# A change to a kernel

A Trainium2 kernel in Tile for eight cores. Each change is traced through the code before it is run; then its result is given, and at the end why.

## The inputs

From the reference program:

~~~python
D_MODEL = 1024
BATCH = 1
SEQ = 1024
DEPTH = 2
CHUNK = 64
N_MIXERS = 2
N_S5 = (DEPTH + 1) // 2
N_GLA = DEPTH // 2
S5_GROUP = 16
S5_GROUPS = D_MODEL // S5_GROUP
S5_STATE = 64
DT_MIN = 1e-3
DT_MAX = 1e-1
GLA_HEADS = 4
GLA_QK = D_MODEL // 2
GLA_DK = GLA_QK // GLA_HEADS
GLA_DV = D_MODEL // GLA_HEADS
GLA_GATE_RANK = 16
GLA_GATE_TAU = 16.0
GLA_IN = 2 * GLA_QK + D_MODEL + GLA_GATE_RANK + D_MODEL
D_FF = 4 * D_MODEL
EPS = 1e-6
kernel_name = "chunk_causal_s5_gla_hybrid"
~~~

The reference program's inputs, by name, type and shape, before any split over the cores:

~~~text
x: bfloat16 [1, 1024, 1024]
c: bfloat16 [1, 1024]
w_ada: bfloat16 [2, 1024, 6144]
b_ada: bfloat16 [2, 6144]
norm_mix: bfloat16 [2, 1024]
norm_mlp: bfloat16 [2, 1024]
s5_a_re: bfloat16 [1, 64, 64]
s5_a_im: bfloat16 [1, 64, 64]
s5_log_dt: bfloat16 [1, 64]
s5_b_re: bfloat16 [1, 64, 64, 16]
s5_b_im: bfloat16 [1, 64, 64, 16]
s5_c_re: bfloat16 [1, 64, 16, 64]
s5_c_im: bfloat16 [1, 64, 16, 64]
s5_d: bfloat16 [1, 1024]
s5_w_glu: bfloat16 [1, 1024, 2048]
gla_w_in: bfloat16 [1, 1024, 3088]
gla_w_gate2: bfloat16 [1, 16, 512]
gla_b_gate: bfloat16 [1, 512]
gla_g_norm: bfloat16 [1, 1024]
gla_w_out: bfloat16 [1, 1024, 1024]
w_ff1: bfloat16 [2, 1024, 4096]
w_ff2: bfloat16 [2, 4096, 1024]
norm_final: bfloat16 [1024]
~~~

## The kernel

This version passes the check below. Parts that the changes do not touch are left out, as marked.

~~~python
import math
from contextlib import ExitStack
import numpy as np
import concourse.bass as bass
import concourse.tile as tile
from concourse import mybir
from concourse.libnrt import PhysicalAddress
from concourse.replica_groups import get_dma_mask_from_physical, logical_to_physical_core_id
from concourse.kernels.custom_comms.mesh import tile_mesh_allgather_device, tile_mesh_alltoall_device
_R8 = ("core_a", "core_b", "hbm")
ALL = [list(range(8))]
BF = mybir.dt.bfloat16
F32 = mybir.dt.float32
ACT = mybir.ActivationFunctionType
OP = mybir.AluOpType
# ... lines 16 to 30 left out
def _route(arm, a, b):
    base = arm.logical - arm.logical % 8
    pa = logical_to_physical_core_id(base + a, arm.node_id_4)
    pb = logical_to_physical_core_id(base + b, arm.node_id_4)
    return PhysicalAddress.from_phys(pb, node_id=arm.node_id_4), get_dma_mask_from_physical(pa, pb)
def _const_tables():
# ... lines 37 to 52 left out
    cst = np.concatenate(
        [ident, rep, maskg, np.tile(pw, (128, 1)), np.tile(cidx, (128, 1)), mc, ms], axis=1
    ).astype(np.float32)
    seg = np.zeros((128, 128), np.float32)
    for j in range(8):
        for r in range(j + 1, 8):
            for c in range(16):
                seg[j * 16 + c, r * 16 + c] = 1.0
    seg = np.concatenate([seg, seg.T], axis=1).astype(np.float32)
    pm = np.zeros((8, 8), np.float32)
    for p in range(8):
        pm[p, p] = 1.0
    return cst, pm, seg
def kernel(tc: tile.TileContext, ins: dict, outs: list) -> None:
    nc = tc.nc
    cst_np, pm_np, seg_np = _const_tables()
    CW = cst_np.shape[1]
    cst_d = nc.inline_tensor(cst_np, name="cst_table")
    seg_d = nc.inline_tensor(seg_np, name="seg_table")
    pm_d = nc.inline_tensor(pm_np, name="pm_table")
    out = outs[0]
    with (
        tc.sbuf_pool(name="wp", bufs=1) as wp,
        tc.sbuf_pool(name="sb", bufs=1) as sb,
# ... lines 77 to 82 stand in the diff
            return wp.tile([128, 4096], BF, name="wchunk", tag="W", bufs=12)
        def PA(name="pa"):
# ... lines 85 to 91 stand in the diff
            keep = name in KEEP or (name[:2] in ("A_", "rv", "ss", "rs") and name not in ("rsx", "ssx", "rsx1", "sst"))
            return (sb if keep else phase[0]).tile(shape, dt, name=name, tag=tag or name, bufs=bufs)
        x = ins["x"]
        xv = x.rearrange("b (c s) d -> c (b s) d", s=8)
        cst = T([128, CW], F32, "cst")
# ... lines 97 to 103 left out
        xtb = T([128, 1024], BF, "xtb")
        pmb = T([128, 8], F32, "pmb")
        bre = ins["s5_b_re"][0].rearrange("g p h -> p g h")
        bim = ins["s5_b_im"][0].rearrange("g p h -> p g h")
        def dup(a):
            return a.unsqueeze(1).broadcast_to([8, 2, 64])
        nc.scalar.dma_start(arow[:, 0], dup(ins["s5_a_re"][0]))
        nc.sync.dma_start(prow1[0:8, :], ins["c"].rearrange("a (k p) -> (a k) p", p=128))
        nc.scalar.dma_start(arow[:, 1], dup(ins["s5_a_im"][0]))
        nc.sync.dma_start(prow1[8:9, :], ins["s5_d"][0:1, :])
        nc.scalar.dma_start(dtb[:], ins["s5_log_dt"][0:1, :].broadcast_to([128, 8]))
        nc.sync.dma_start(cst[:], cst_d[:, :])
        nc.scalar.dma_start(Craw[:, 0, :], ins["s5_c_re"][0].rearrange("g h p -> (g h) p"))
        nc.sync.dma_start(BB[0:64, 0], bre)
        nc.scalar.dma_start(Craw[:, 1, :], ins["s5_c_im"][0].rearrange("g h p -> (g h) p"))
# ... lines 119 to 121 left out
        nc.sync.dma_start(xtb[:], x[0, bass.ds(pid * 128, 128), :])
        ident32 = cst[:, 0:128]
        rep32 = cst[:, 128:256]
        maskg = cst[:, 256:264]
        pw = cst[:, 264:280]
        cidx = cst[:, 280:408]
        maskc = cst[:, 408:424]
        masks = cst[:, 424:432]
        big_dmas = []
        def sync_dep(d, on, why):
            tc.add_manual_dep(
                d.ins, on.ins.name,
# ... lines 134 to 136 left out
        def big_dma(dst, src, hold=None):
            half = dst.shape[1] // 2
            for sl in (slice(0, half), slice(half, 2 * half)):
                d = nc.sync.dma_start(dst[:, sl], src[:, sl])
                if hold is not None:
                    sync_dep(d, hold, "a message goes first")
                    hold = None
                if len(big_dmas) >= 3:
# ... lines 145 to 161 stand in the diff
            big_dma(
                t[:].rearrange("p (ko c) -> p ko c", ko=8),
                w2d[:, c0 : c0 + 512].rearrange("(ko p) c -> p ko c", p=128),
                hold,
            )
            return t[:].rearrange("p (ko c) -> p ko c", ko=8)
        def load_rows(w2d, r0):
            t = W()
            big_dma(
                t[:].rearrange("p (ko c) -> p ko c", ko=4),
                w2d[r0 : r0 + 512, :].rearrange("(ko p) c -> p ko c", p=128),
            )
            return t[:].rearrange("p (ko c) -> p ko c", ko=4)
        nfb = T([128, 1024], BF, "nfb")
# ... lines 176 to 188 stand in the diff
        nc.vector.memset(halfpi[:], math.pi / 2)
        half = T([128, 1], F32, "half")
        nc.vector.memset(half[:], 0.5)
        E = T([128, 8, 15, 16], BF, "E")
        zc = T([128, 8, 129], BF, "zc")
        zs = T([128, 8, 129], BF, "zs")
        nc.vector.memset(E[:, :, 8:15, :], 0.0)
        nc.vector.memset(zc[:, :, 0:1], 0.0)
        nc.vector.memset(zs[:, :, 0:1], 0.0)
        nc.gpsimd.dma_start(prow2[0:16, :], ins["norm_mix"].rearrange("a (k p) -> (a k) p", p=128))
        for l in range(2):
            nc.gpsimd.dma_start(
                prow2[44 + 6 * l : 50 + 6 * l, :],
                ins["b_ada"][l, bass.ds(pid * 768, 768)].rearrange("(k p) -> k p", p=128),
            )
        nc.gpsimd.dma_start(pmb[:], pm_d[bass.ds(pid, 1), :].broadcast_to([128, 8]))
        nc.gpsimd.dma_start(prow2[16:32, :], ins["norm_mlp"].rearrange("a (k p) -> (a k) p", p=128))
        nc.gpsimd.dma_start(prow2[32:40, :], ins["gla_g_norm"].rearrange("a (k p) -> (a k) p", p=128))
        nc.gpsimd.dma_start(prow2[40:44, :], ins["gla_b_gate"].rearrange("a (k p) -> (a k) p", p=128))
        identb = T([128, 128], BF, "identb")
        nc.vector.tensor_copy(identb[:], ident32)
        junkA = T([128, 1024], BF, "junkA")
        def rstd_of(dst, parts, width):
            v = T([128, width], F32, "rv", bufs=2)
            if len(parts) == 2:
                nc.gpsimd.tensor_scalar(v[:], parts[0], parts[1], EPS, OP.add, OP.add)
# ... lines 215 to 246 left out
        pv1 = T([128, 9], F32, "pv1")
# ... lines 248 to 268 left out
        ctn = T(gc, F32, "ctn")
# ... lines 270 to 279 left out
        csb = T([128, 8, 2], BF, "csb")
# ... lines 281 to 283 left out
        crn = T(gc, F32, "crn")
        ctr = T(gc, F32, "ctr")
# ... lines 286 to 289 left out
        ptt = PT("prowT_ps")
        nc.tensor.transpose(ptt[:, 8:64], prow2[:], identb[0:56, 0:56])
        CC = T([128, 3, 8, 16], BF, "CC")
# ... lines 293 to 297 left out
        Lr = T(g16, F32, "Lr")
        nc.vector.tensor_tensor(Lr[:], mag[:], pcos[:], OP.mult)
        Li = T(g16, F32, "Li")
        nc.vector.tensor_tensor(Li[:], mag[:], psin[:], OP.mult)
        fm = T([128, 3, 8], F32, "fm")
        nc.vector.tensor_scalar(
            fm[:, 0:3:2, :], Lr[:, :, 8].unsqueeze(1).broadcast_to([128, 2, 8]), -1.0, None, OP.add
        )
        nc.vector.tensor_copy(fm[:, 1, :], Li[:, :, 8])
# ... lines 307 to 309 left out
        nc.vector.tensor_tensor(f1[:], fm[:, 0:2], iv[:, 1:2, :].broadcast_to([128, 2, 8]), OP.mult)
        nc.vector.tensor_tensor(f2[:], fm[:, 1:3], iv[:, 2:4, :], OP.mult)
        nc.vector.tensor_tensor(ff[:], f1[:], f2[:], OP.add)
# ... lines 313 to 315 left out
        nc.vector.tensor_tensor(Bb[:], BB[:, 0:2], ff[:, 0].unsqueeze(1).unsqueeze(3).broadcast_to(b2), OP.mult)
        nc.vector.tensor_tensor(bt[:], BB[:, 1:3], ff[:, 1].unsqueeze(1).unsqueeze(3).broadcast_to(b2), OP.mult)
        nc.vector.tensor_tensor(Bb[:], Bb[:], bt[:], OP.add)
        V = T([128, 8, 8, 16], BF, "V")
        Wm = T([128, 8, 8, 16], BF, "Wm")
        hb = [128, 4, 8, 16]
        def outer(eng, L, p0, M_, hf, name):
            gs = slice(hf * 4, hf * 4 + 4)
            o = T(hb, BF, name, bufs=2)
            eng.tensor_tensor(
                o[:], L[:, gs, p0 : p0 + 8].unsqueeze(3).broadcast_to(hb), M_[:, gs, :].unsqueeze(2).broadcast_to(hb), OP.mult
            )
# ... lines 328 to 354 stand in the diff
                for ko in range(8):
                    wt = wada[l * 2 + ko // 4][:, 0:3072].rearrange("p (ko c) -> p ko c", ko=4)
                    nc.tensor.matmul(
                        pmod[:, 2 * b : 2 * b + 2],
                        wt[:, ko % 4, b * 128 : b * 128 + 128],
                        csb[:, ko, :],
                        start=(ko == 0),
                        stop=(ko == 7),
                    )
            return pmod
        pte = PT("e_ps")
        ptev = pte[:].rearrange("p (g c) -> p g c", g=8)
        ETt = T([128, 8, 192], BF, "ETt")
        pmod = mod_gemv(0)
# ... lines 369 to 389 stand in the diff
            if s % 4 == 3:
                nc.scalar.mul(xn[:, :, s, :], xos, rsx[:, s : s + 1])
            else:
                nc.vector.tensor_scalar(xn[:, :, s, :], xos, rsx[:, s : s + 1], None, OP.mult)
        sinT = T(gc, BF, "sinT")
        nc.scalar.activation(sinT[:], ctr[:], ACT.Sin, scale=TWO_PI)
# ... lines 396 to 402 stand in the diff
                for t in range(8):
                    o = gg * 128 + t * 16
                    nc.tensor.matmul(
                        pm[:, o : o + 16],
                        E[:, g, 7 - t : 15 - t, :].rearrange("p j h -> p (j h)"),
                        Cn[:, g, :],
# ... lines 409 to 415 stand in the diff
        def usrc(g):
# ... lines 417 to 431 stand in the diff
        mv = mods[:].rearrange("p l r b -> p l (r b)")
        def vec(l, v):
            return mv[:, l, v * 8 : v * 8 + 8]
        Asc = {}
        def make_scales(l):
            for nm, v, base in (("mix", 1, 8), ("mlp", 4, 24)):
                a = T([128, 8], F32, "A_%s%d" % (nm, l))
                nc.vector.scalar_tensor_tensor(
# ... lines 440 to 445 stand in the diff
            own[:], pmo[:, 0:16].rearrange("p (v k) -> p v k", v=2), pmb[:].unsqueeze(1).broadcast_to([128, 2, 8]), OP.mult
        )
        nc.vector.tensor_reduce(osel[:], own[:], mybir.AxisListType.X, OP.add)
        nc.vector.scalar_tensor_tensor(ownv[:, 0:1], osel[:, 1:2], 1.0, nown[:], OP.add, OP.mult)
        nc.vector.tensor_copy(ownv[:, 1:2], osel[:, 0:1])
        dia = T([128, 3, 8], F32, "dia")
        d3 = [128, 3, 8]
        nc.vector.tensor_tensor(
            dia[:], maskg.unsqueeze(1).broadcast_to(d3), ownv[:].unsqueeze(2).broadcast_to(d3), OP.mult
# ... lines 455 to 460 stand in the diff
        nc.gpsimd.tensor_tensor(
            Dd[:], ident32.unsqueeze(1).broadcast_to(gc), gsd[:, 2, :].unsqueeze(2).broadcast_to(gc), OP.mult
        )
        for g in range(8):
            if g % 2 == 0:
                nc.vector.tensor_scalar(u[:, g, :], usrc(g), gsd[:, 0, g : g + 1], gsd[:, 1, g : g + 1], OP.mult, OP.add)
            else:
# ... lines 468 to 474 stand in the diff
        zt = T([128, 8, 8, 16], BF, "zt")
        pws = []
        for hf in range(2):
            pw1, pw2 = PA("w_ps"), PA("w2_ps")
            pws.append((pw1, pw2))
            for gg in range(4):
                g = hf * 4 + gg
# ... lines 482 to 487 stand in the diff
            nc.vector.tensor_tensor(zin[:, gs, :], p1, cosT[:, gs, :], OP.mult)
            nc.vector.tensor_tensor(zi2[:, gs, :], p2, sinT[:, gs, :], OP.mult)
            nc.vector.tensor_tensor(zin[:, gs, :], zin[:, gs, :], zi2[:, gs, :], OP.add)
        def scan_out(hf, eng):
            gs = slice(hf * 4, hf * 4 + 4)
            for g in range(hf * 4, hf * 4 + 4):
                nc.vector.tensor_tensor_scan(
                    z[:, g, :], mag[:, g, 15:16].broadcast_to([128, 128]), zin[:, g, :], 0.0, OP.mult, OP.add
                )
            eng.tensor_tensor(zc[:, gs, 1:129], z[:, gs, :], cosT[:, gs, :], OP.mult)
            eng.tensor_tensor(zs[:, gs, 1:129], z[:, gs, :], sinT[:, gs, :], OP.mult)
        def y_out(hf):
            py = PA("y_ps")
            for gg in range(4):
                g = hf * 4 + gg
# ... lines 503 to 505 left out
                nc.tensor.matmul(o, zc[:, g, 0:128], V[:, g].rearrange("p t h -> p (t h)"), start=False, stop=False)
                nc.tensor.matmul(o, zs[:, g, 0:128], Wm[:, g].rearrange("p t h -> p (t h)"), start=False, stop=True)
            return nc.scalar.activation(
                zt[:, :, hf * 4 : hf * 4 + 4, :].rearrange("p t g h -> p g t h"),
                py[:].rearrange("p (g t h) -> p g t h", g=4, t=8),
                ACT.Gelu_apprx_tanh,
            )
        rotate_in(0)
        scan_out(0, nc.gpsimd)
        y_out(0)
        rotate_in(1)
# ... lines 517 to 526 stand in the diff
        pmt1 = PA("modT_ps")
# ... lines 528 to 535 stand in the diff
        h4 = [128, 4, 128]
        smask = T(h4, F32, "smask")
        nc.gpsimd.memset(smask[:], 1.0)
        nc.gpsimd.memset(smask[:, :, 0:1], 0.0)
        gbuf = T([128, 8192], BF, "gbuf", tag="oa")
        gcur = [0]
        def carve(shape, name):
            n = int(np.prod(shape[1:]))
            v = gbuf[:, gcur[0] : gcur[0] + n]
            gcur[0] += n
            if len(shape) == 3:
                v = v.rearrange("p (a b) -> p a b", a=shape[1])
            elif len(shape) == 4:
                v = v.rearrange("p (a b c) -> p a b c", a=shape[1], b=shape[2])
            return v
        scT = carve([128, 4, 128], "scT")
# ... lines 552 to 576 stand in the diff
            for t in range(4):
                o = (hf * 4 + t) * 128
                nc.tensor.transpose(ptz[:, t * 128 : t * 128 + 128], zr[:, o : o + 128], identb[:])
            zsrc = ptz[:, 0:512].rearrange("p (t r c) -> p r c t", t=4, r=8)
            zdst = zT[:, :, :, hf * 4 : hf * 4 + 4]
            if hf == 0:
                nc.vector.tensor_copy(zdst, zsrc)
            else:
                nc.scalar.copy(zdst, zsrc)
        PIECES = ((0, 512), (512, 256), (768, 256))
        xr = T([128, 1024], F32, "xr")
        wglu = ins["s5_w_glu"][0]
        zk = [zT[:, k].rearrange("p c t -> p (c t)") for k in range(8)]
        ssq = T([128, 4], F32, "ssq", bufs=2)
        def square_piece(i, ss):
            o, w = PIECES[i]
            nc.scalar.activation(
                junkA[:, o : o + w], xr[:, o : o + w], ACT.Square, scale=1.0 / 32.0, accum_out=ss[:, i : i + 1]
            )
        def glu_out(i, sg, pvl):
# ... lines 597 to 606 stand in the diff
                nc.tensor.matmul(pgt[:], zk[k], wg[:, k, :], start=(k == 0), stop=(k == 7))
            th = T([128, 512], F32, "glu_th", tag="f0", bufs=2)
# ... lines 609 to 615 stand in the diff
                    nc.tensor.matmul(pvl[:], zk[k], wv[:, k, :], start=(k == 0), stop=(k == 7))
# ... lines 617 to 622 stand in the diff
                    pvl = PA("glu_v")
                    for k in range(8):
# ... lines 625 to 635 stand in the diff
            rs = T([128, 1], F32, "rs_row", bufs=2)
            nc.vector.tensor_scalar(s01[:], ss[:, 0:1], ss[:, 1:2], EPS, OP.add, OP.add)
            nc.vector.tensor_tensor(v[:], ss[:, 2:3], s01[:], OP.add)
# ... lines 639 to 648 stand in the diff
            nc.scalar.mul(hn2[:], xr[:, 640:1024], rs[:])
            pts = [PT("h_ps"), PT("h_ps2")]
            for k in range(8):
                hk = hn[:, k * 128 : k * 128 + 128] if k < 5 else hn2[:, k * 128 - 640 : k * 128 - 512]
                nc.tensor.transpose(pts[k // 5][:, k * 128 : k * 128 + 128], hk, identb[:])
            hT = T([128, 8, 128], BF, "hT", bufs=2)
            A = Asc[nm, l]
            sh = vec(l, vsh)
            for k in range(8):
                src = pts[k // 5][:, k * 128 : k * 128 + 128]
                if k < 5:
# ... lines 660 to 665 stand in the diff
            tt = T([128, 512], F32, "res_t", tag="f2", bufs=2)
# ... lines 667 to 674 stand in the diff
            for m in range(8):
                w1c = load_cols(w1, m * 512, holds.get(m))
                pa = PA("ff1")
                for mi in range(4):
                    for i, ko in enumerate(KO):
                        nc.tensor.matmul(
# ... lines 681 to 688 stand in the diff
                    aT[:, m * 4 : m * 4 + 4, :].rearrange("p a b -> p (a b)"), rl[:], rl[:], OP.mult
                )
            py = [PA("ff2")[:, 0:w] for _, w in PIECES]
            w2c = [load_rows(w2, kc * 512) for kc in range(8)]
            def mm(kk, i):
                o, w = PIECES[i]
                nc.tensor.matmul(
                    py[i], aT[:, kk, :], w2c[kk // 4][:, kk % 4, o : o + w], start=(kk == 0), stop=(kk == 31)
                )
            for kk in range(24):
                for i in range(3):
                    mm(kk, i)
            ss2 = T([128, 4], F32, "ssq", bufs=2)
            for i in range(3):
                for kk in range(24, 32):
# ... lines 704 to 717 stand in the diff
        glrT = T([16, 128], BF, "glrT")
        nc.vector.tensor_copy(glrT[:], pgl[0:16, 0:128])
        def heads_T(p, w, heads):
            for h in heads:
                for ko in range(8):
                    nc.tensor.matmul(
                        p[:, h * 128 : h * 128 + 128], w[:, ko, h * 128 : h * 128 + 128], hT[:, ko, :],
                        start=(ko == 0), stop=(ko == 7),
                    )
        def tok_proj(p, c0, hold=None):
            w = load_cols(win, c0, hold)
            for ko in range(8):
                nc.tensor.matmul(p[:], hT[:, ko, :], w[:, ko, :], start=(ko == 0), stop=(ko == 7))
        wk = load_cols(win, 512)
        pk = PA("k_ps")
        pga = ps.tile([128, 512], F32, name="gate_pre", tag="T", bufs=2)
        for h in range(4):
            nc.tensor.matmul(pga[:, h * 128 : h * 128 + 128], wg2[:, h * 128 : h * 128 + 128], glrT[:], start=True, stop=True)
        zg = T(h4, F32, "zg", tag="f0", bufs=2)
        nc.vector.tensor_tensor(
            zg[:], pga[:].rearrange("p (h t) -> p h t", h=4), pv[:, 48:52].unsqueeze(2).broadcast_to(h4), OP.add
        )
        za = T(h4, F32, "za", tag="f1", bufs=2)
        zb = T(h4, F32, "zb", tag="f2", bufs=2)
        nc.scalar.activation(za[:], zg[:], ACT.Tanh, scale=0.5)
        nc.vector.scalar_tensor_tensor(zb[:], za[:], -1.0, za[:], OP.mult, OP.max)
        lnv = T(h4, F32, "lnv", tag="f1", bufs=2)
# ... lines 745 to 747 left out
        gcs = T(h4, F32, "gcs", tag="f0", bufs=2)
        nc.vector.tensor_tensor_scan(
            gcs[:].rearrange("p h t -> p (h t)"), smask[:].rearrange("p h t -> p (h t)"),
            la[:].rearrange("p h t -> p (h t)"), 0.0, OP.mult, OP.add,
        )
        kx = T(h4, F32, "kx", tag="f1", bufs=2)
        nc.vector.tensor_tensor(kx[:], gcs[:, :, 127:128].broadcast_to(h4), gcs[:], OP.subtract)
# ... lines 755 to 757 left out
        nc.scalar.activation(kd[:], kx[:], ACT.Exp, scale=1.0 / 16.0)
        kx0 = T([128, 4, 64], F32, "kx0")
        nc.vector.tensor_tensor(kx0[:], gcs[:, :, 63:64].broadcast_to([128, 4, 64]), gcs[:, :, 0:64], OP.subtract)
        gtr = T([128, 4], F32, "gtr")
        tile_mesh_alltoall_device(tc, gtr[:], gtm[:], "R (S c) f -> S (R c) f", replica_groups=ALL, stream="decay")
        heads_T(pk, wk, range(4))
        vb = carve([128, 1024], "vb")
        pvv = [PA("v_ps") for _ in range(2)]
        for n in range(2):
            tok_proj(pvv[n], 1024 + n * 512)
        nc.scalar.copy(vb[:, 0:512], pvv[0][:])
        pk4 = pk[:].rearrange("p (h t) -> p h t", h=4)
        kT2 = carve(h4, "kT2")
        nc.vector.tensor_tensor(kT2[:], pk4, kd[:], OP.mult)
        nc.scalar.copy(vb[:, 512:1024], pvv[1][:])
        kd0 = T([128, 4, 64], BF, "kd0")
        nc.scalar.activation(kd0[:], kx0[:], ACT.Exp, scale=1.0 / 16.0)
# ... lines 775 to 786 stand in the diff
        for h in range(4):
            nc.tensor.matmul(
                pkv[h // 2][:, (h % 2) * 256 : (h % 2) * 256 + 256], ktok[:, h, :], vb[:, h * 256 : h * 256 + 256],
                start=True, stop=True,
            )
        pdg = PA("dg_ps")
        nc.tensor.matmul(pdg[:], segT, xg[:].rearrange("p h t -> p (h t)"), start=True, stop=True)
        pq = PA("q_ps")
        heads_T(pq, load_cols(win, 0), range(4))
        nc.scalar.copy(kvm[:, 0:512], pkv[0][:])
# ... lines 797 to 800 left out
        tile_mesh_alltoall_device(tc, kvr[:], kvm[:], "R (S c) f -> S (R c) f", replica_groups=ALL)
        wx = T(h4, BF, "wx")
        nc.scalar.activation(wx[:].rearrange("p h t -> p (h t)"), pdg[:], ACT.Exp, scale=1.0 / 16.0)
        nc.vector.tensor_tensor(wx[:], wx[:], segb[:].unsqueeze(1).broadcast_to(h4), OP.mult)
        nc.scalar.mul(qT[:].rearrange("p h t -> p (h t)"), pq[:], 128.0 ** -0.5)
        dd = T([128, 4, 2], F32, "dd")
        nc.scalar.activation(dd[:], gcs[:, :, 63:128:64], ACT.Exp, scale=1.0 / 16.0)
        srg = carve([128, 1024], "srg")
        ths = []
        def r_out(n, prr):
            th = T([128, 512], F32, "glu_th", tag="f0", bufs=2)
            nc.scalar.activation(th[:], prr[:], ACT.Tanh, scale=0.5)
            nc.vector.scalar_tensor_tensor(th[:], th[:], 1.0, prr[:], OP.add, OP.mult)
# ... lines 814 to 854 left out
        for h in (0, 1, 2, 3):
            nc.scalar.activation(
                junkA[:, 0:256], pos[h][:, 0:256], ACT.Square, scale=1.0 / 16.0, accum_out=ss4[:, h : h + 1]
# ... lines 858 to 862 left out
        ogT = T([128, 8, 128], BF, "hT", tag="hT", bufs=2)
        wout = ins["gla_w_out"][0]
        wos = [load_cols(wout, 0), load_cols(wout, 512)]
        pyo = [PA("wout_ps")[:, 0:w] for _, w in PIECES]
        for hp in range(2):
# ... lines 868 to 870 left out
            for k in range(4 * hp, 4 * hp + 4):
                nc.tensor.transpose(pto[:, (k % 4) * 128 : (k % 4) * 128 + 128], og[:, k * 128 : k * 128 + 128], identb[:])
            dst = ogT[:, 4 * hp : 4 * hp + 4, :].rearrange("p k t -> p (k t)")
            nc.scalar.copy(dst, pto[:, 0:512])
        ssq = T([128, 4], F32, "ssq", bufs=2)
        for i, (o, w) in enumerate(PIECES):
            oo = o % 512
            for k in range(8):
                nc.tensor.matmul(pyo[i], ogT[:, k, :], wos[o // 512][:, k, oo : oo + w], start=(k == 0), stop=(k == 7))
            residual_piece(pyo[i], i, gates[1, 2], ssq)
        ssq = mlp(1, ssq, None, {2: kv_out, 3: st_out})
# ... lines 882 to 904 stand in the diff
~~~

## The check

Each version is built for the chip and then run in the instruction-level simulator with its race detector on. The run must end, and the outputs must be finite and agree with the reference within bounds. A version can fail by a data race, a semaphore race, a deadlock, NaN or inf, wrong values, a read of memory that it has not written, or a refusal by the build. The simulator fills memory that was never written with NaN and refuses most reads of bytes that still belong to an earlier tile. Tile gives a tile its slot at its first write; tiles of one tag take their slots in the order in which the code first writes them, while other ready work may be reordered; a deadlock over slots is found when the kernel is built. The race detector takes semaphore waits and drains, with what follows from them, as order. Queue order serves between TensorE's matmuls and transposes, except in the row-tile case below; on another engine it does not order a compute instruction's write after an earlier compute instruction's read, whatever the distance. It also counts as data races, when nothing orders them, two engines on one PSUM bank and 32-partition quadrant, reads included; two matmuls from different row tiles of one tiling mode into one bank and quadrant; and two Pool instructions in which different Q7 cores both read or both write the same 16 partitions, the cores being counted from each operand's start partition. A wait on an engine's compute instruction covers its earlier compute instructions. Most reads of SBUF or PSUM bytes last written under another tensor's name are refused, padding included.

## Change 1, to the kernel above

~~~diff
--- before.py
+++ after.py
@@ -77,6 +77,7 @@
         tc.psum_pool(name="ps", bufs=1) as ps,
         ExitStack() as ctx,
         ExitStack() as sched,
+        ExitStack() as cblock,
     ):
         pid = nc.partition_id()
         def W():
@@ -85,7 +86,7 @@
             return ps.tile([128, 512], F32, name=name, tag="A", bufs=6)
         def PT(name="pt"):
             return ps.tile([128, 1024], BF, name=name, tag="T", bufs=2)
-        KEEP = {"cst", "identb", "pv", "neghalf", "half", "segt", "moda", "xtb", "junkA", "zr", "csb", "modo", "modm", "modo1", "modm1", "moda1", "mods", "nfb", "gnb", "wg2", "wglr"}
+        KEEP = {"cst", "identb", "pv", "neghalf", "half", "segt", "moda", "xtb", "junkA", "zr", "csb", "modo", "modm", "modo1", "modm1", "moda1", "mods", "nfb", "gnb", "wg2", "wglr", "gate02", "gate05", "ghl0", "ghl1", "rsx"}
         sched.enter_context(tc.manual_schedule(engines={ET.PE, ET.SP, ET.DVE, ET.Activation, ET.Pool}))
         phase = [ctx.enter_context(tc.sbuf_pool(name="s5p", bufs=1))]
         def T(shape, dt, name, tag=None, bufs=1):
@@ -145,17 +146,19 @@
                     sync_dep(d, big_dmas[-3], "bounded loads in flight")
                 big_dmas.append(d)
         wada = []
-        for l in range(2):
-            for kh in range(2):
-                t = W()
-                wada.append(t)
-                big_dma(
-                    t[:, 0:3072].rearrange("p (ko c) -> p ko c", ko=4),
-                    ins["w_ada"][l, kh * 512 : kh * 512 + 512, bass.ds(pid * 768, 768)].rearrange(
-                        "(ko p) c -> p ko c", p=128
-                    ),
-                )
-            if l == 0:
+        def load_wada(l, kh, hold=None):
+            t = W()
+            wada.append(t)
+            big_dma(
+                t[:, 0:3072].rearrange("p (ko c) -> p ko c", ko=4),
+                ins["w_ada"][l, kh * 512 : kh * 512 + 512, bass.ds(pid * 768, 768)].rearrange(
+                    "(ko p) c -> p ko c", p=128
+                ),
+                hold,
+            )
+        for l, kh in ((0, 0), (0, 1), (1, 0)):
+            load_wada(l, kh)
+            if kh == 1:
                 nc.sync.dma_start(xo[:], xv[:, :, bass.ds(pid * 128, 128)])
         def load_cols(w2d, c0, hold=None):
             t = W()
@@ -176,13 +179,8 @@
         gnb = T([128, 1024], BF, "gnb")
         wg2 = T([16, 512], BF, "wg2")
         wglr = T([128, 8, 16], BF, "wglr")
-        nc.sync.dma_start(wglr[:], ins["gla_w_in"][0, :, 2048:2064].rearrange("(ko p) c -> p ko c", p=128))
-        nc.sync.dma_start(wg2[:], ins["gla_w_gate2"][0])
         segt = T([128, 256], F32, "segt")
-        nc.sync.dma_start(segt[:], seg_d[:, :])
         seg, segT = segt[:, 0:128], segt[:, 128:256]
-        nc.sync.dma_start(gnb[:], ins["gla_g_norm"][0:1, :].broadcast_to([128, 1024]))
-        nc.sync.dma_start(nfb[:], ins["norm_final"][:].unsqueeze(0).broadcast_to([128, 1024]))
         neghalf = T([128, 8], F32, "neghalf")
         nc.vector.memset(neghalf[:], -0.5)
         halfpi = T([128, 1], F32, "halfpi")
@@ -328,27 +326,28 @@
             return o
         rsx1 = T([128, 1], F32, "rsx1")
         rstd_of(rsx1[:], [ssx[:]], 1)
+        pv = T([128, 64], F32, "pv")
+        nc.vector.tensor_copy(pv[:, 8:64], ptt[:, 8:64])
         rmask = T([128, 16], F32, "rmask")
         nc.vector.tensor_scalar(rmask[:], maskc, rsx1[:], None, OP.mult)
         prm = PA("rm_ps")
         nc.tensor.matmul(prm[0:16, 0:8], rmask[:], masks, start=True, stop=True)
         rrow = T([16, 8], F32, "rrow")
         rsx = T([128, 8], F32, "rsx")
+        moda = T([48, 128], F32, "moda")
+        moda1 = T([48, 128], F32, "moda1")
+        zr = T([128, 1024], BF, "zr")
+        cs5 = cblock.enter_context(
+            tc.collective(replica_groups=ALL, shared_outs=[rsx[:], moda[:], moda1[:], zr[:]], sems=4)
+        )
+        def s5_gather(k, dst, own):
+            n = cs5.remote_dma_broadcast_einops(dst, own, remote_sem=cs5.sems[k], repeat="R p f -> S (R p) f")
+            cs5.wait_inc(cs5.sems[k], n, acquire=[dst])
         e2 = [outer(nc.gpsimd, Li, 0, Bb[:, 1], hf, "e2") for hf in range(2)]
         e1 = [outer(nc.vector, Lr, 0, Bb[:, 0], hf, "e1") for hf in range(2)]
         nc.vector.tensor_copy(rrow[:], prm[0:16, 0:8])
-        tile_mesh_allgather_device(tc, rsx[:], rrow[:], "R p f -> S (R p) f", replica_groups=ALL)
+        s5_gather(0, rsx[:], rrow[:])
         nc.vector.tensor_tensor(E[:, 0:4, 0:8, :], e1[0][:], e2[0][:], OP.add)
-        nc.vector.tensor_tensor(ctr[:], ctn[:], crn[:], OP.subtract)
-        nc.vector.tensor_tensor(E[:, 4:8, 0:8, :], e1[1][:], e2[1][:], OP.add)
-        pv = T([128, 64], F32, "pv")
-        nc.vector.tensor_copy(pv[:, 8:64], ptt[:, 8:64])
-        nsel = T([128, 8], F32, "nsel")
-        nown = T([128, 1], F32, "nown")
-        nc.vector.tensor_tensor(nsel[:], pv[:, 8:16], pmb[:], OP.mult)
-        nc.vector.tensor_reduce(nown[:], nsel[:], mybir.AxisListType.X, OP.add)
-        ownv = T([128, 3], F32, "ownv")
-        nc.vector.tensor_copy(ownv[:, 2:3], pv1[:, 8:9])
         def mod_gemv(l):
             pmod = PA("mod_ps")
             for b in range(6):
@@ -369,21 +368,31 @@
         modo = T([128, 6], F32, "modo")
         nc.vector.tensor_tensor(modo[:], pmod[:, 0:12:2], pv[:, 52:58], OP.add)
         nc.vector.tensor_tensor(modo[:], pmod[:, 1:12:2], modo[:], OP.add)
+        nc.vector.tensor_tensor(E[:, 4:8, 0:8, :], e1[1][:], e2[1][:], OP.add)
         pmt = PA("modT_ps")
         nc.tensor.transpose(pmt[0:6, 0:128], modo[:], ident32)
         modm = T([6, 128], F32, "modm")
-        nc.vector.tensor_copy(modm[:], pmt[0:6, 0:128])
+        modm_out = nc.vector.tensor_copy(modm[:], pmt[0:6, 0:128])
+        load_wada(1, 1, modm_out)
+        nc.vector.tensor_tensor(ctr[:], ctn[:], crn[:], OP.subtract)
+        nsel = T([128, 8], F32, "nsel")
+        nown = T([128, 1], F32, "nown")
+        nc.vector.tensor_tensor(nsel[:], pv[:, 8:16], pmb[:], OP.mult)
+        nc.vector.tensor_reduce(nown[:], nsel[:], mybir.AxisListType.X, OP.add)
+        ownv = T([128, 3], F32, "ownv")
+        nc.vector.tensor_copy(ownv[:, 2:3], pv1[:, 8:9])
+        v1 = [outer(nc.vector, Lr, 8, CC[:, 0], hf, "v1") for hf in range(2)]
         nc.scalar.activation(crn[:], ctr[:], ACT.Abs)
         w1_, w2_ = [None, None], [None, None]
+        s5_gather(1, moda[:], modm[:])
         w1_[0] = outer(nc.gpsimd, Lr, 8, CC[:, 1], 0, "w1")
-        moda = T([48, 128], F32, "moda")
-        tile_mesh_allgather_device(tc, moda[:], modm[:], "R p f -> S (R p) f", replica_groups=ALL)
         for hf in range(2):
             gs = slice(hf * 4, hf * 4 + 4)
             for g in range(hf * 4, hf * 4 + 4):
                 nc.tensor.transpose(ptev[:, g], E[:, g, 0:8, :].rearrange("p j h -> p (j h)"), identb[:])
-            ett = nc.scalar.copy(ETt[:, gs, 0:128], ptev[:, gs])
-            nc.vector.tensor_scalar(ETt[:, gs, 128:192], ptev[:, gs, 0:64], -1.0, None, OP.mult)
+            nc.scalar.copy(ETt[:, gs, 0:128], ptev[:, gs])
+            if hf == 0:
+                nc.vector.tensor_scalar(ETt[:, gs, 128:192], ptev[:, gs, 0:64], -1.0, None, OP.mult)
         xn = T([128, 8, 8, 16], BF, "xn")
         for s in range(8):
             xos = xo[:, s, :].rearrange("p (g h) -> p g h", g=8)
@@ -396,7 +405,7 @@
         cosT = T(gc, BF, "cosT")
         nc.scalar.activation(cosT[:], crn[:], ACT.Sin, scale=-TWO_PI, bias=halfpi[:])
         M = T([128, 8, 128], BF, "M")
-        for hf in range(2):
+        def m_half(hf):
             pm = PA("m_ps")
             for gg in range(4):
                 g = hf * 4 + gg
@@ -409,7 +418,11 @@
                         start=True,
                         stop=True,
                     )
+            return pm
+        def m_out(hf, pm):
             nc.scalar.copy(M[:, hf * 4 : hf * 4 + 4, :].rearrange("p g c -> p (g c)"), pm[:])
+        pm0 = m_half(0)
+        m_out(0, pm0)
         ptu = PT("u_ps")
         ptu2 = PT("u_ps2")
         u = T([128, 8, 128], BF, "u")
@@ -417,15 +430,6 @@
             return (ptu if g % 2 == 0 else ptu2)[:, g * 128 : g * 128 + 128]
         for g in range(8):
             nc.tensor.transpose(usrc(g), xn[:, g].rearrange("p s h -> p (s h)"), identb[:])
-        v1 = [outer(nc.vector, Lr, 8, CC[:, 0], hf, "v1") for hf in range(2)]
-        v2 = [outer(nc.vector, Li, 8, CC[:, 1], hf, "v2") for hf in range(2)]
-        w2_[0] = outer(nc.gpsimd, Li, 8, CC[:, 2], 0, "w2")
-        nc.gpsimd.tensor_tensor(Wm[:, 0:4], w1_[0][:], w2_[0][:], OP.add)
-        w1_[1] = outer(nc.gpsimd, Lr, 8, CC[:, 1], 1, "w1")
-        w2_[1] = outer(nc.gpsimd, Li, 8, CC[:, 2], 1, "w2")
-        nc.gpsimd.tensor_tensor(Wm[:, 4:8], w1_[1][:], w2_[1][:], OP.add)
-        for hf in range(2):
-            nc.vector.tensor_tensor(V[:, hf * 4 : hf * 4 + 4], v1[hf][:], v2[hf][:], OP.add)
         pmo = PA("mods_ps")
         nc.tensor.transpose(pmo[:, 0:48], moda[:], ident32[0:48, 0:48])
         mods = T([128, 2, 8, 6], F32, "mods")
@@ -440,6 +444,8 @@
                     a[:], vec(l, v), 1.0, pv[:, base + 8 * l : base + 8 * l + 8], OP.add, OP.mult
                 )
                 Asc[nm, l] = a
+        pm1 = m_half(1)
+        m_out(1, pm1)
         own = T([128, 2, 8], F32, "own")
         osel = T([128, 2], F32, "osel")
         nc.vector.tensor_tensor(
@@ -455,6 +461,39 @@
         )
         prep = PA("rep_ps")
         nc.tensor.matmul(prep[:, 0:24], rep32, dia[:].rearrange("p v g -> p (v g)"), start=True, stop=True)
+        nc.vector.tensor_scalar(ETt[:, 4:8, 128:192], ptev[:, 4:8, 0:64], -1.0, None, OP.mult)
+        nc.vector.tensor_copy(mods[:, 0], pmo[:, 0:48].rearrange("p (r b) -> p r b", r=8))
+        gates, ghl, gps = {}, {}, {}
+        def gate_split(l):
+            g2 = mv[:, l].rearrange("p (v k) -> p v k", v=6)[:, 2::3, :]
+            hl = T([128, 2, 2, 8], BF, "ghl%d" % l)
+            nc.vector.tensor_copy(hl[:, 0], g2)
+            nc.vector.tensor_tensor(hl[:, 1], g2, hl[:, 0], OP.subtract)
+            ghl[l] = hl
+        def gate_mm(l, v):
+            for n in range(2):
+                pg = PA("gate_ps")
+                for k in range(4):
+                    kb = n * 4 + k
+                    for i in range(2):
+                        nc.tensor.matmul(
+                            pg[:, k * 128 : k * 128 + 128],
+                            ghl[l][:, i, v // 3, kb : kb + 1].broadcast_to([128, 128]), identb[:],
+                            start=(i == 0), stop=(i == 1),
+                        )
+                gps[l, v, n] = pg
+        def gate_out(l, v, scale=1.0):
+            gt = T([128, 1024], F32, "gate%d%d" % (l, v))
+            for n in range(2):
+                nc.scalar.mul(gt[:, n * 512 : n * 512 + 512], gps[l, v, n][:], scale)
+            gates[l, v] = gt
+        v2 = [outer(nc.vector, Li, 8, CC[:, 1], 0, "v2")]
+        w2_[0] = outer(nc.gpsimd, Li, 8, CC[:, 2], 0, "w2")
+        nc.gpsimd.tensor_tensor(Wm[:, 0:4], w1_[0][:], w2_[0][:], OP.add)
+        w1_[1] = outer(nc.gpsimd, Lr, 8, CC[:, 1], 1, "w1")
+        w2_[1] = outer(nc.gpsimd, Li, 8, CC[:, 2], 1, "w2")
+        nc.gpsimd.tensor_tensor(Wm[:, 4:8], w1_[1][:], w2_[1][:], OP.add)
+        gate_split(0)
         gsd = T([128, 3, 8], F32, "gsd")
         nc.vector.tensor_copy(gsd[:].rearrange("p v g -> p (v g)"), prep[:, 0:24])
         Dd = T([128, 8, 128], BF, "Dd")
@@ -468,7 +507,9 @@
                 nc.scalar.activation(
                     u[:, g, :], usrc(g), ACT.Identity, scale=gsd[:, 0, g : g + 1], bias=gsd[:, 1, g : g + 1]
                 )
-        nc.vector.tensor_copy(mods[:, 0], pmo[:, 0:48].rearrange("p (r b) -> p r b", r=8))
+        v2.append(outer(nc.vector, Li, 8, CC[:, 1], 1, "v2"))
+        for hf in range(2):
+            nc.vector.tensor_tensor(V[:, hf * 4 : hf * 4 + 4], v1[hf][:], v2[hf][:], OP.add)
         z = T([128, 8, 128], BF, "z")
         zin = T([128, 8, 128], BF, "zin")
         zi2 = T([128, 8, 128], BF, "zi2")
@@ -482,6 +523,9 @@
                 nc.tensor.matmul(pw1[:, gg * 128 : gg * 128 + 128], ETt[:, g, 0:128], u[:, g, :], start=True, stop=True)
                 nc.tensor.matmul(pw2[:, gg * 128 : gg * 128 + 128], ETt[:, g, 64:192], u[:, g, :], start=True, stop=True)
         pmod1 = mod_gemv(1)
+        for v in (2, 5):
+            gate_mm(0, v)
+            gate_out(0, v, 0.5 if v == 2 else 1.0)
         def rotate_in(hf):
             gs = slice(hf * 4, hf * 4 + 4)
             p1, p2 = (p[:].rearrange("p (g c) -> p g c", g=4) for p in pws[hf])
@@ -517,10 +561,10 @@
         scan_out(1, nc.vector)
         gelu_out = y_out(1)
         make_scales(0)
-        zr = T([128, 1024], BF, "zr")
-        tile_mesh_alltoall_device(
-            tc, zr[:], zt[:].rearrange("p t g h -> p (t g h)"), "R (S c) f -> S (R c) f", replica_groups=ALL
-        )
+        n_a2a = cs5.remote_dma_broadcast_einops(
+            zr[:], zt[:].rearrange("p t g h -> p (t g h)"), remote_sem=cs5.sems[2], rearrange="R (S c) f -> S (R c) f"
+        )
+        cs5.wait_inc(cs5.sems[2], n_a2a, acquire=[zr[:]])
         modo1 = T([128, 6], F32, "modo1")
         nc.vector.tensor_tensor(modo1[:], pmod1[:, 0:12:2], pv[:, 58:64], OP.add)
         nc.vector.tensor_tensor(modo1[:], pmod1[:, 1:12:2], modo1[:], OP.add)
@@ -528,8 +572,8 @@
         nc.tensor.transpose(pmt1[0:6, 0:128], modo1[:], ident32)
         modm1 = T([6, 128], F32, "modm1")
         nc.vector.tensor_copy(modm1[:], pmt1[0:6, 0:128])
-        moda1 = T([48, 128], F32, "moda1")
-        tile_mesh_allgather_device(tc, moda1[:], modm1[:], "R p f -> S (R p) f", replica_groups=ALL)
+        s5_gather(3, moda1[:], modm1[:])
+        cblock.close()
         ctx.close()
         phase[0] = ctx.enter_context(tc.sbuf_pool(name="late", bufs=1, reuse_waits="tile"))
         nc.gpsimd.tensor_scalar(gnb[:], gnb[:], 0.5, None, OP.mult)
@@ -552,25 +596,6 @@
         nc.gpsimd.memset(scT[64:128, :, 0:64], 0.0)
         segb = T([128, 128], BF, "segb")
         nc.gpsimd.tensor_copy(segb[:], seg)
-        gates = {}
-        def make_gate(l, v, scale):
-            g32 = T([128, 8], F32, "g32", bufs=2)
-            gb = T([128, 2, 8], BF, "gb", bufs=2)
-            nc.vector.tensor_scalar(g32[:], vec(l, v), scale, None, OP.mult)
-            nc.vector.tensor_copy(gb[:, 0], g32[:])
-            nc.vector.tensor_tensor(gb[:, 1], g32[:], gb[:, 0], OP.subtract)
-            gt = T([128, 1024], F32, "gate%d%d" % (l, v))
-            for n in range(2):
-                pg = PA("gate_ps")
-                for k in range(4):
-                    kb = n * 4 + k
-                    for i in range(2):
-                        nc.tensor.matmul(
-                            pg[:, k * 128 : k * 128 + 128], gb[:, i, kb : kb + 1].broadcast_to([128, 128]), identb[:],
-                            start=(i == 0), stop=(i == 1),
-                        )
-                nc.scalar.copy(gt[:, n * 512 : n * 512 + 512], pg[:])
-            gates[l, v] = gt
         zT = T([128, 8, 16, 8], BF, "zT")
         for hf in range(2):
             ptz = PT("z_ps")
@@ -597,10 +622,16 @@
             o, w = PIECES[i]
             nc.vector.tensor_tensor(sg, sg, pvl, OP.mult)
             nc.vector.tensor_tensor(xr[:, o : o + w], sg, xtb[:, o : o + w], OP.add)
+        def layer1_vectors():
+            pmo1 = PA("mods_ps")
+            nc.tensor.transpose(pmo1[:, 0:48], moda1[:], ident32[0:48, 0:48])
+            nc.vector.tensor_copy(mods[:, 1], pmo1[:, 0:48].rearrange("p (r b) -> p r b", r=8))
+            make_scales(1)
+            gate_split(1)
         sgs = []
         for n in range(2):
             ns = slice(n * 512, n * 512 + 512)
-            wg = load_cols(wglu, 1024 + n * 512, ett if n == 0 else None)
+            wg = load_cols(wglu, 1024 + n * 512, None)
             wv = load_cols(wglu, n * 512)
             pgt = PA("glu_g")
             for k in range(8):
@@ -609,7 +640,6 @@
             nc.scalar.activation(th[:], pgt[:], ACT.Tanh, scale=0.5)
             sg = T([128, 512], F32, "glu_sg", tag="f1", bufs=2)
             if n == 0:
-                make_gate(0, 2, 0.5)
                 nc.vector.scalar_tensor_tensor(sg[:], th[:], 1.0, gates[0, 2][:, ns], OP.add, OP.mult)
                 pvl = PA("glu_v")
                 for k in range(8):
@@ -617,6 +647,7 @@
                 glu_out(0, sg[:], pvl[:])
             else:
                 nc.vector.scalar_tensor_tensor(sg[:], th[:], 1.0, gates[0, 2][:, ns], OP.add, OP.mult)
+                layer1_vectors()
                 square_piece(0, ssq)
                 for i in (1, 2):
                     o = PIECES[i][0] - 512
@@ -625,11 +656,11 @@
                         nc.tensor.matmul(pvl[:, 0:256], zk[k], wv[:, k, o : o + 256], start=(k == 0), stop=(k == 7))
                     glu_out(i, sg[:, o : o + 256], pvl[:, 0:256])
                     square_piece(i, ssq)
-        def layer1_vectors():
-            pmo1 = PA("mods_ps")
-            nc.tensor.transpose(pmo1[:, 0:48], moda1[:], ident32[0:48, 0:48])
-            nc.vector.tensor_copy(mods[:, 1], pmo1[:, 0:48].rearrange("p (r b) -> p r b", r=8))
-            make_scales(1)
+        nc.sync.dma_start(wglr[:], ins["gla_w_in"][0, :, 2048:2064].rearrange("(ko p) c -> p ko c", p=128))
+        nc.sync.dma_start(wg2[:], ins["gla_w_gate2"][0])
+        nc.sync.dma_start(segt[:], seg_d[:, :])
+        nc.sync.dma_start(gnb[:], ins["gla_g_norm"][0:1, :].broadcast_to([128, 1024]))
+        nc.sync.dma_start(nfb[:], ins["norm_final"][:].unsqueeze(0).broadcast_to([128, 1024]))
         def rstd_of_row(ss, tag):
             s01 = T([128, 1], F32, "s01", bufs=2)
             v = T([128, 1], F32, "rv1", bufs=2)
@@ -639,10 +670,10 @@
             nc.gpsimd.tensor_tensor(rs[:], v[:], neghalf[:, 0:1], OP.pow)
             return rs
         KO = (0, 5, 1, 6, 2, 7, 3, 4)
-        def norm_T(l, nm, vsh, ss, filler=None):
+        def norm_T(l, nm, vsh, ss, gate=None):
             rs = rstd_of_row(ss, "%s%d" % (nm, l))
-            if filler is not None:
-                filler()
+            if gate is not None:
+                gate_mm(*gate)
             hn = T([128, 640], BF, "hn")
             hn2 = T([128, 384], BF, "hn2")
             nc.vector.tensor_scalar(hn[:], xr[:, 0:640], rs[:], None, OP.mult)
@@ -660,6 +691,8 @@
                     nc.vector.tensor_scalar(hT[:, k, :], src, A[:, k : k + 1], sh[:, k : k + 1], OP.mult, OP.add)
                 else:
                     nc.scalar.activation(hT[:, k, :], src, ACT.Identity, scale=A[:, k : k + 1], bias=sh[:, k : k + 1])
+            if gate is not None:
+                gate_out(*gate)
             return hT
         def residual_piece(py, i, gate, ss):
             o, w = PIECES[i]
@@ -667,8 +700,8 @@
             nc.vector.tensor_tensor(tt[:, 0:w], py, gate[:, o : o + w], OP.mult)
             nc.vector.tensor_tensor(xr[:, o : o + w], xr[:, o : o + w], tt[:, 0:w], OP.add)
             square_piece(i, ss)
-        def mlp(l, ss, filler=None, holds={}, inside=None):
-            hT = norm_T(l, "mlp", 3, ss, filler)
+        def mlp(l, ss, gate=None, holds={}):
+            hT = norm_T(l, "mlp", 3, ss, gate)
             w1 = ins["w_ff1"][l]
             w2 = ins["w_ff2"][l]
             aT = T([128, 32, 128], BF, "aT")
@@ -681,8 +714,6 @@
                             pa[:, mi * 128 : mi * 128 + 128], w1c[:, ko, mi * 128 : mi * 128 + 128], hT[:, ko, :],
                             start=(i == 0), stop=(i == 7),
                         )
-                if m == 2 and inside is not None:
-                    inside()
                 rl = T([128, 512], F32, "relu", bufs=2)
                 nc.scalar.activation(rl[:], pa[:], ACT.Relu)
                 nc.vector.tensor_tensor(
@@ -704,14 +735,9 @@
                     mm(kk, i)
                 residual_piece(py[i], i, gates[l, 5], ss2)
             return ss2
-        def inside_mlp0():
-            make_gate(0, 5, 1.0)
-            layer1_vectors()
-            make_gate(1, 2, 1.0)
-            make_gate(1, 5, 1.0)
-        ssq = mlp(0, ssq, None, {2: gelu_out}, inside_mlp0)
+        ssq = mlp(0, ssq, (1, 2), {0: gelu_out})
         win = ins["gla_w_in"][0]
-        hT = norm_T(1, "mix", 0, ssq)
+        hT = norm_T(1, "mix", 0, ssq, (1, 5))
         pgl = ps.tile([128, 512], F32, name="glr_ps", tag="T", bufs=2)
         for i, ko in enumerate(KO):
             nc.tensor.matmul(pgl[0:16, 0:128], wglr[:, ko, :], hT[:, ko, :], start=(i == 0), stop=(i == 7))
@@ -775,12 +801,12 @@
         ptk = PT("kt_ps")
         for h in range(4):
             nc.tensor.transpose(ptk[:, h * 128 : h * 128 + 128], kT2[:, h], identb[:])
+        ktok = carve([128, 4, 128], "ktok")
+        nc.vector.tensor_copy(ktok[:].rearrange("p h d -> p (h d)"), ptk[:, 0:512])
         xg = T(h4, F32, "xg", tag="f2", bufs=2)
         nc.vector.tensor_tensor(
             xg[:], seg.unsqueeze(1).broadcast_to(h4), gtr[:].unsqueeze(2).broadcast_to(h4), OP.mult
         )
-        ktok = carve([128, 4, 128], "ktok")
-        nc.vector.tensor_copy(ktok[:].rearrange("p h d -> p (h d)"), ptk[:, 0:512])
         qT = carve(h4, "qT")
         kvm = carve([128, 1024], "kvm")
         pkv = [PA("kv_ps") for _ in range(2)]
@@ -882,23 +908,26 @@
         rs = rstd_of_row(ssq, "fin")
         NP = 4
         on = T([128, NP, 1024 // NP], BF, "on")
-        oa = T([128, NP, 8, 1024 // NP], BF, "oa", tag="oa")
+        oa = T([128, NP, 7, 1024 // NP], BF, "oa", tag="oa")
         onf = on[:].rearrange("p n f -> p (n f)")
         for n in range(NP):
             ns = slice(n * 1024 // NP, (n + 1) * 1024 // NP)
             nc.vector.scalar_tensor_tensor(onf[:, ns], xr[:, ns], rs[:], nfb[:, ns], OP.mult, OP.mult)
-        outv = out[0].rearrange("(r p) (n f) -> p n r f", p=128, n=NP)
+        outv = out[0, 128:1024, :].rearrange("(r p) (n f) -> p n r f", p=128, n=NP)
         with tc.collective(replica_groups=ALL, shared_outs=[oa[:]], sems=NP) as cc:
             for arm in tc.SwitchCoreId([ET.Pool, ET.SP], n=128):
                 me = arm.logical % 8
-                to, mask = _route(arm, me, 0)
-                for n in range(NP):
-                    cc.remote_dma(
-                        oa[:, n, me, :], on[:, n, :], remote_sem=cc.sems[n],
-                        pid=to.pnc, routing_id=to.rid, dma_engine_mask=mask,
-                    )
-                if me == 0:
-                    total = sum(_route(arm, r, 0)[1].bit_count() for r in range(8))
+                if me > 0:
+                    to, mask = _route(arm, me, 0)
+                    for n in range(NP):
+                        cc.remote_dma(
+                            oa[:, n, me - 1, :], on[:, n, :], remote_sem=cc.sems[n],
+                            pid=to.pnc, routing_id=to.rid, dma_engine_mask=mask,
+                        )
+                else:
+                    cc.wait_entry_barrier(synchronizes=[oa[:]])
+                    total = sum(_route(arm, r, 0)[1].bit_count() for r in range(1, 8))
+                    nc.sync.dma_start(out[0, 0:128, :], onf)
                     for n in range(NP):
                         cc.wait_inc(cc.sems[n], total, acquire=[oa[:, n]])
                         nc.sync.dma_start(outv[:, n], oa[:, n])
~~~

### Trace

1. The diff, in order.
 - `cblock` is added, an ExitStack. KEEP gains the gate02/05, ghl and rsx names, which moves them to pool `sb`.
 - The `wada` loads become `load_wada`: three at the start and the fourth after `modm_out`. Tag W has 12 slots.
 - The DMAs into `wglr`, `wg2`, `segt`, `gnb` and `nfb` leave the preamble and reappear after the GLU loop.
 - `pv`, `moda`, `moda1` and `zr` are made earlier. Collective `cs5` has 4 semaphores and replaces two allgathers, the alltoall and a third allgather.
 - DVE work is reordered: `E`, `ctr`, `nsel`, `v1`, `v2` and `V`. The second `ETt[:, 4:8, 128:192]` read of `e_ps` (tag T, 2 banks) moves behind `prep`.
 - `m_ps` is split into halves. `gate_split`/`gate_mm`/`gate_out` replace `make_gate` (tag A, 6 banks).
 - `layer1_vectors` moves into the GLU loop. `norm_T` and `mlp` take a gate tuple. `ktok` moves before `xg`.
 - The last gather drops core 0's own block, so `oa` has 7 rows.

2. `load_wada`. The order is (0,0), (0,1), (1,0), then (1,1). `mod_gemv` reads `wada[l * 2 + ko // 4]`, so l=1 reads entries 2 and 3, and entry 3 is appended before `mod_gemv(1)` is traced. `xo` is loaded once, at (0,1), as before. Four W slots are taken and the GLU adds four, under 12. This closes.

3. Gates. `mv[:, l]` has 48 columns. With v=6 and `2::3`, rows 2 and 5 remain, giving [128,2,8], which matches `hl[:, 0]`. For v=2, `v // 3` is 0; for v=5 it is 1. The high and low bf16 parts are summed in PSUM with `start=(i == 0)`, and each column group of 128 is finished before the next starts, so the clearing of bits by a later `start` leaves finished data alone. Scale 0.5 is kept for (0,2) and 1.0 for the others. `ghl0` is written after `mods[:, 0]`. `ghl1` is written in `layer1_vectors`, before `gate_mm(1, 2)` in `mlp(0)`. The values close.

4. Tag A around `gate_mm(0, 2)`. Four `w_ps`/`w2_ps` tiles and `pmod1` are live, which is 5 of 6. The first gate tile takes the sixth bank. The second needs a release: `gate_out` n=0 on ACT needs only the first tile's matmuls, and `rotate_in(0)` on DVE needs only the first half's `w_ps`/`w2_ps` matmuls, `cosT` and `sinT`. Neither waits for the second gate tile. No cycle here.

5. Tag T around `ptu2`. Two slots exist. `pte` holds one until its last reader, `ETt[:, 4:8, 128:192]`. `ptu` and `ptu2` are both live until `u` is formed, so the first write of `ptu2` (the transpose at g=1) needs `pte` released. That reader now stands on DVE after `own`, and `own` reads `pmo`, whose PE transpose stands after the g=1 transpose. If both queues keep code order, PE waits for DVE and DVE for PE, a cycle. If Tile may move the ready `ETt` read ahead of `own`, there is none: it needs only the e transposes. `tc.manual_schedule(engines={ET.PE, ET.SP, ET.DVE, ...})` hints at code order, but its meaning is not printed. This stays a possible deadlock.

6. The moved loads, reader by reader.
 - `wglr` is read at `pgl`, after `mlp(0)`, and the DMA is traced after the GLU loop. It closes.
 - `wg2` is read at `pga`, later still. It closes.
 - `nfb` is read at the final norm. It closes.
 - `gnb`: the line `nc.gpsimd.tensor_scalar(gnb[:], gnb[:], 0.5, None, OP.mult)` still stands directly after the `late` pool is opened, before `zT`, before the GLU loop, and so before `nc.sync.dma_start(gnb[:], ...)`.
 - `segt`: the line `nc.gpsimd.tensor_copy(segb[:], seg)` stands just before `zT`, and `seg` is `segt[:, 0:128]`. Its DMA too now follows the GLU loop.

7. Does another line write `gnb` or `segt` first? Both are made once by `T(...)` in the preamble and the diff deletes the only printed loads there. The stretch from the preamble to those two Pool lines has left-out parts, but the deletions show these as the tiles' loads, and the re-added lines repeat them word for word. No printed writer precedes the reads.

8. Could Tile order the later DMA before the Pool read? Tile derives dependencies from access history in traced order. A read traced before the write gives a write-after-read edge: the DMA must follow the Pool read. No edge makes the read wait. For `segt`, the tile gets its slot at its first write, and at `tensor_copy(segb, seg)` there has been none, so the bytes are unowned or unwritten. For `gnb`, the Pool instruction reads its own input before anything filled it. Both are reads of memory never written, on any schedule. Even if tolerated, the DMA would then overwrite `gnb` unscaled, and `segb`, which masks `wx`, would hold NaN.

9. `cs5`. The shared outs `rsx`, `moda`, `moda1` and `zr` are all in `sb` through KEEP. Each transfer has its own semaphore 0 to 3 and waits for the count returned by its own send. The Trainium skill asks for one semaphore per transfer in flight, since a shared one can be filled by another DMA's increments; four are used for four. `cblock.close()` precedes `ctx.close()`, and the sends of `rrow` and `zt` are traced while their pool is open. How the block guards entry is not printed.

10. Last gather. Cores 1 to 7 write `oa[:, n, me - 1, :]`, rows 0 to 6. Core 0 stores `onf` to rows 0 to 127 and `oa` to rows 128 to 1023, and 896 = 7·128. `total` sums r=1..7, matching the seven senders. `oa` shrinks to 7168 elements in a tag sized 8192. This closes.

11. `ktok` before `xg`. Both read earlier results, and `carve` keeps its order: `ktok` is still carved before `qT`. This closes.

12. Weighing. The reads of `segt` and `gnb` before their only loads are certain on every order of the queues and are already fixed when the instructions are traced. The tag T cycle of step 5 depends on strict queue order and on the build accepting the trace up to scheduling. Forecast: the version fails on reading a tile never written, with the slot deadlock as the second possibility.

Verdict before the run: it reads memory that it has not written, or goes out of bounds (chance of passing: 3 in 100).

### Result

The version deadlocked.

~~~text
concourse.bass_interp.DeadlockException: Deadlock detected!
Tile u_ps2_436 (needed by I-439, InstMatmult from kernel.py::432) is waiting for a slot of tag 'T' of pool 'ps' (bufs=2); all of that tag's slots are held by e_ps_298, u_ps_435.
If the tiles on a line above must be live at the same time, raise bufs= for their tag or give some of them another tag.
Core 0, ins I-440, InstMatmult from kernel.py::432 deadlocked waiting for instruction I-439, InstMatmult from kernel.py::432 to start in instruction I-440
Core 0, ins I-441, InstMatmult from kernel.py::432 deadlocked waiting for instruction I-440, InstMatmult from kernel.py::432 to start in instruction I-441
Core 0, ins I-444, InstMatmult from kernel.py::432 deadlocked waiting for instruction I-442, InstMatmult from kernels/tile_own_8
~~~

## Trying a fix

Step 5 is confirmed: u_ps2_436, needed by I-439, wants a tag T slot; e_ps_298 and u_ps_435 hold both. The delayed `ETt[:, 4:8, 128:192]` read must precede `own`. Steps 6 to 8 also hold: the Pool readers of `gnb` and `segt` must follow their loads. The message is cut.

~~~diff
--- before.py
+++ after.py
@@ -424,4 +424,5 @@
         pm0 = m_half(0)
         m_out(0, pm0)
+        nc.vector.tensor_scalar(ETt[:, 4:8, 128:192], ptev[:, 4:8, 0:64], -1.0, None, OP.mult)
         ptu = PT("u_ps")
         ptu2 = PT("u_ps2")
@@ -462,5 +463,4 @@
         prep = PA("rep_ps")
         nc.tensor.matmul(prep[:, 0:24], rep32, dia[:].rearrange("p v g -> p (v g)"), start=True, stop=True)
-        nc.vector.tensor_scalar(ETt[:, 4:8, 128:192], ptev[:, 4:8, 0:64], -1.0, None, OP.mult)
         nc.vector.tensor_copy(mods[:, 0], pmo[:, 0:48].rearrange("p (r b) -> p r b", r=8))
         gates, ghl, gps = {}, {}, {}
@@ -577,5 +577,4 @@
         ctx.close()
         phase[0] = ctx.enter_context(tc.sbuf_pool(name="late", bufs=1, reuse_waits="tile"))
-        nc.gpsimd.tensor_scalar(gnb[:], gnb[:], 0.5, None, OP.mult)
         h4 = [128, 4, 128]
         smask = T(h4, F32, "smask")
@@ -595,6 +594,4 @@
         scT = carve([128, 4, 128], "scT")
         nc.gpsimd.memset(scT[64:128, :, 0:64], 0.0)
-        segb = T([128, 128], BF, "segb")
-        nc.gpsimd.tensor_copy(segb[:], seg)
         zT = T([128, 8, 16, 8], BF, "zT")
         for hf in range(2):
@@ -738,4 +735,7 @@
         ssq = mlp(0, ssq, (1, 2), {0: gelu_out})
         win = ins["gla_w_in"][0]
+        nc.gpsimd.tensor_scalar(gnb[:], gnb[:], 0.5, None, OP.mult)
+        segb = T([128, 128], BF, "segb")
+        nc.gpsimd.tensor_copy(segb[:], seg)
         hT = norm_T(1, "mix", 0, ssq, (1, 5))
         pgl = ps.tile([128, 512], F32, name="glr_ps", tag="T", bufs=2)
~~~

The `e_ps` reader now needs only transposes that stand ahead of `u_ps2` on PE, so its slot is released without `own`. Scaling `gnb` and filling `segb` after `mlp(0)` puts both behind their DMAs and before their printed users. No tile is added. The remaining risk is a hidden fault in `cs5`, in the entry barrier of the last gather, or in the tag A slots around the gate tiles, which were counted and appear to close. Chance of passing: 72 in 100.

The patched version passed the check.

The patched version passed, so the run confirms that its edits together end the deadlock; it was not run on a chip. The patch cures the fault. It moves the `e_ps` read back ahead of `ptu`, still later than it stood before change 1, and places the Pool work on `gnb` and `segb` after `mlp(0)`. Directly behind the moved loads it would also follow them. The `gnb` and `segt` hunks were not tested alone, so no run proves their need.

## Why change 1 failed

A tile that needs a taken slot waits until every read and write of one holder is done. `ptu` and `ptu2` are live together because `usrc(g)` alternates between them, so both tag T slots are theirs and `e_ps` has to go first. Its last reader may therefore not stand behind anything that needs the g=1 transpose or a later PE instruction.

Before the change that reader stood in the transpose loop, ahead of `own` on DVE, and needed only the transposes into `pte`. `manual_schedule` lists PE and DVE; its meaning is not printed, but the deadlock and its cure fit queues that keep the code's order.

A second rule was at stake. An edge from a read to a later write makes only the write wait, so in straight-line code, as here, a load traced after its reader never feeds it. Before the change both loads stood in the preamble. The runs did not show this fault separately.

On a chip. The build stops while the instructions are being ordered, so no program exists and nothing reaches a chip.

The trace in hindsight. Step 5 formed the exact cycle and then left it as only possible: "If Tile may move the ready `ETt` read ahead of `own`, there is none". The printed `tc.manual_schedule(engines={ET.PE, ET.SP, ET.DVE, ET.Activation, ET.Pool})` names both queues, and the diff places the reader by hand. Step 12 then ranked the cycle second. A slot deadlock is found when the kernel is built, so it is met before the simulator sees either read.

Steps 6 to 8 found a second fault, the Pool reads of `gnb` and `segt` traced ahead of their only printed loads. The first run did not reach them, and the patched version puts both readers behind the loads, so neither run shows them as failures. That the check would have failed on them is likely but unshown.

Step 4's count of five banks assumes that the earlier tag A tiles are released; it is otherwise sound.

To carry over. When a change delays the last reader of a PSUM tile under a manual schedule, follow that reader's engine back to the instruction it now stands behind, and check that neither it nor anything ahead of it on that queue needs the PE instruction that waits for the slot or one behind that instruction.
